# A change to a kernel

A Trainium2 kernel in raw Bass. Each change is traced through the code before it is run; then its result is given, and at the end why.

## The inputs

From the reference program:

~~~python
D_MODEL = 1024
BATCH = 1
SEQ = 256
DEPTH = 2
GRID_W = 64
CTX_LEN = 256
QBLK = 128
EPS = 1e-6
NEG_INF = -1e30
ROPE_DIM = 64
ROPE_BASE = 10000.0
N_MOD = 9
FFN_DIM = 2816
FFN_RES = 0.5
N_BRANCH = 3
DIFF_D = 64
DIFF_HEADS = D_MODEL // (2 * DIFF_D)
DIFF_V = 2 * DIFF_D
WIN_HEAD_DIM = 64
WIN_Q_HEADS = D_MODEL // WIN_HEAD_DIM
WIN_KV_HEADS = WIN_Q_HEADS // 4
WIN_GROUP = WIN_Q_HEADS // WIN_KV_HEADS
WINDOW = 128
WIN_SCALE = WIN_HEAD_DIM ** -0.5
MLA_HEADS = D_MODEL // 128
MLA_Q_RANK = 384
MLA_KV_RANK = 256
MLA_NOPE = 128
MLA_ROPE = ROPE_DIM
MLA_V = 128
MLA_SCALE = (MLA_NOPE + MLA_ROPE) ** -0.5
MIX_SPLITS = (
    DIFF_HEADS * 2 * DIFF_D,
    DIFF_HEADS * 2 * DIFF_D,
    DIFF_HEADS * DIFF_V,
    WIN_Q_HEADS * WIN_HEAD_DIM,
    WIN_KV_HEADS * WIN_HEAD_DIM,
    WIN_KV_HEADS * WIN_HEAD_DIM,
    MLA_Q_RANK,
    MLA_KV_RANK,
    MLA_ROPE,
    N_BRANCH * D_MODEL,
)
MIX_IN = sum(MIX_SPLITS)
_drawn_inputs = setup_inputs
def setup_inputs(seed: int = 0) -> dict:
    key = jax.random.key(seed)
    ks = jax.random.split(key, 19)
    nrm = lambda k, shape, scale: scale * jax.random.normal(k, shape, jnp.float32)
    return {
        'x': nrm(ks[0], (BATCH, SEQ, D_MODEL), 1.0),
        'c': nrm(ks[1], (BATCH, D_MODEL), 1.0),
        'ctx': nrm(ks[2], (BATCH, CTX_LEN, D_MODEL), 1.0),
        'c_ctx': nrm(ks[3], (D_MODEL,), 1.0),
        'ada_w': nrm(ks[4], (DEPTH, D_MODEL, N_MOD * D_MODEL), 0.3 * D_MODEL ** -0.5),
        'ada_b': nrm(ks[5], (DEPTH, N_MOD * D_MODEL), 0.02),
        'norm_g': 1.0 + nrm(ks[6], (DEPTH, 6, D_MODEL), 0.02),
        'ffn_w_in': nrm(ks[7], (DEPTH, 2, D_MODEL, 2 * FFN_DIM), D_MODEL ** -0.5),
        'ffn_w_out': nrm(ks[8], (DEPTH, 2, FFN_DIM, D_MODEL), FFN_DIM ** -0.5),
        'mix_w_in': nrm(ks[9], (DEPTH, D_MODEL, MIX_IN), D_MODEL ** -0.5),
        'diff_lambda': nrm(ks[10], (DEPTH, 4, DIFF_D), 0.1),
        'diff_subln_g': 1.0 + nrm(ks[11], (DEPTH, DIFF_V), 0.02),
        'win_sink': nrm(ks[12], (DEPTH, WIN_Q_HEADS), 0.5),
        'mla_q_norm_g': 1.0 + nrm(ks[13], (DEPTH, MLA_Q_RANK), 0.02),
        'mla_kv_norm_g': 1.0 + nrm(ks[14], (DEPTH, MLA_KV_RANK), 0.02),
        'mla_w_uq': nrm(ks[15], (DEPTH, MLA_Q_RANK, MLA_HEADS * (MLA_NOPE + MLA_ROPE)), MLA_Q_RANK ** -0.5),
        'mla_w_ukv': nrm(ks[16], (DEPTH, MLA_KV_RANK, MLA_HEADS * (MLA_NOPE + MLA_V)), MLA_KV_RANK ** -0.5),
        'branch_w': nrm(ks[17], (DEPTH, N_BRANCH, D_MODEL, D_MODEL), D_MODEL ** -0.5),
        'mix_w_out': nrm(ks[18], (DEPTH, D_MODEL, D_MODEL), D_MODEL ** -0.5),
    }
def setup_inputs(seed=0):
    import zlib
    import numpy as np
    out = dict(_drawn_inputs(seed))
    spreads = {}
    factors = {'norm_g': 5.389,
     'diff_lambda': 5.383,
     'diff_subln_g': 8.0,
     'win_sink': 8.0,
     'mla_q_norm_g': 8.0,
     'mla_kv_norm_g': 8.0}
    for name, (base, spread) in spreads.items():
        noise = np.random.default_rng([zlib.crc32(name.encode()), seed]).standard_normal(out[name].shape)
        drawn = base * np.exp(spread * noise) if base else spread * noise
        out[name] = jnp.asarray(drawn.astype(out[name].dtype))
    for name, factor in factors.items():
        out[name] = (out[name] * factor).astype(out[name].dtype)
    return out
~~~

## The kernel

This version passes the check below. Parts that the changes do not touch are left out, as marked.

~~~python
import itertools
from contextlib import ExitStack
import numpy as np
import concourse.bass as bass
from concourse import mybir
F32 = mybir.dt.float32
F32R = mybir.dt.float32r
ALU = mybir.AluOpType
ACT = mybir.ActivationFunctionType
AX_X = mybir.AxisListType.X
P = 128
D = 1024
KC = D // P
S = 256
T = 512
LAYERS = 2
FFN = 2816
FC = FFN // P
N_MOD = 9
GRID_W = 64
# ... lines 21 to 25 left out
QC, KVC = Q_RANK // P, KV_RANK // P
# ... lines 27 to 29 left out
SILU = "silu_and_others"
EXP_TANH = "exp_and_others"
RAW = 4
SPLIT = 2
BANKS = 2
# ... lines 35 to 48 stand in the diff
        self.c, self.step, self.i = c, step, i
    def plus(self, k):
        return Idx(self.c + k, self.step, self.i)
    def val(self, extra=0):
        if isinstance(self.i, int):
# ... lines 54 to 65 left out
def wait(eng, sem, value):
    if isinstance(value, int) and value <= 0:
        return
    eng.wait_ge(sem, value)
# ... lines 70 to 76 left out
class Phase:
    def __init__(self, kind, layer, src=None, tokens=None, first=0, iters=0, groups=0, tiles=0, adds=None,
                 sub=None, post=None, pre=None, vectors=(), per_tile=1, dst=None, cols=0, x=None,
                 kpg=0, mode=None, blocks=0, nq=0, r=0, inside=(), scale=1.0, side=(), after=None, span=None,
                 head=False, fresh=False, products=(), half=False):
        self.kind, self.layer, self.src, self.tokens, self.first = kind, layer, src, tokens, first
        self.iters, self.groups, self.tiles, self.adds = iters, groups, tiles, dict(adds or {})
        self.sub, self.post, self.pre, self.vectors = sub, post, pre, vectors
        self.per_tile, self.dst, self.cols, self.x, self.kpg = per_tile, dst, cols, x, kpg
        self.mode, self.blocks, self.nq, self.r, self.inside = mode, blocks, nq, r, inside
        self.scale, self.side, self.after = scale, side, after
        self.span = slice(*(span or (0, tokens)))
        self.head, self.fresh, self.products, self.halved = head, fresh, products, half
# ... lines 90 to 112 left out
def make_plan():
# ... lines 114 to 131 left out
        first_half.products = (add("y", layer, span=(S, T), **kw),)
# ... lines 133 to 139 left out
    for layer in range(LAYERS):
        last = layer == LAYERS - 1
        nq = S if last else T
        def ffn(sub, tokens, post, pre, head=None):
            made = vectors[(layer, sub)]
            first = 0
            if head:
                products = add("head", layer, src="ffn_in", sub=sub, tokens=S, iters=1, groups=HEAD, tiles=HEAD,
# ... lines 148 to 164 left out
        for half in range(2):
            products = (
# ... lines 167 to 215 left out
    for ph in plan:
        ph.g, ph.n, ph.half, ph.at, ph.heads = g, n, pairs, dict(at), heads
# ... lines 218 to 246 left out
    for ph in plan:
# ... lines 248 to 250 left out
    for ph in plan:
        ph.overlapped = id(ph) in insiders
    products = [ph for ph in plan if ph.iters]
    products[0].peel_first = True
    next(ph for ph in products if ph.kind == "rope").peel_first = True
    products[-1].peel_last = True
    return plan, g
def build(nc, io, silu_rows, x_kept, out):
    plan, all_groups = make_plan()
    lambda_init = [0.8 - 0.6 * float(np.exp(-0.3 * l)) for l in range(LAYERS)]
    with ExitStack() as ctx:
        def sb(name, shape, dt=F32):
            return ctx.enter_context(nc.sbuf_tensor(name, shape, dt))
# ... lines 264 to 269 left out
        cos = sb("cos", [P, S])
        sin = sb("sin", [P, S])
        ident = sb("ident", [P, P])
        mask = sb("mask", [P, 2, P])
# ... lines 274 to 279 left out
        mods = sb("mods", [P, LAYERS, N_MOD, KC, 2])
        ada_b = sb("ada_b", [P, LAYERS, N_MOD, KC, 2])
        norm_g = sb("norm_g", [P, LAYERS, 6, KC, 2])
        cvec = sb("cvec", [P, KC, 2])
        subg = sb("subg", [P, LAYERS])
        lat_g = sb("lat_g", [P, LAYERS, QC + KVC])
        dlam = sb("dlam", [64, LAYERS, 4])
# ... lines 287 to 290 left out
        sink = sb("sink", [P, LAYERS, 16])
# ... lines 292 to 302 left out
        def at(name, shape, offset, dt=F32):
            assert offset + int(np.prod(shape[1:])) * 4 <= arena_bytes, name
            return nc.alloc_sbuf_tensor_at(name, shape, dt, offset=arena_at + offset)
        KB = 1024
        shift_w = at("shift_w", [P, KC, D], 0)
        scale_w = at("scale_w", [P, KC, D], 32 * KB)
# ... lines 309 to 323 left out
        v_a = at("v_a", [P, 4, D], 32 * KB)
# ... lines 325 to 330 left out
        v_c = at("v_c", [P, 4, D], 56 * KB)
# ... lines 332 to 349 left out
        ident_r = at("ident_r", [P, P], 110 * KB, F32R)
        mask_r = at("mask_r", [P, 2, P], 110 * KB + 512, F32R)
        ps = ctx.enter_context(nc.psum_tensor("ps", [P, 8, 512], F32))
        def sem(name):
# ... lines 354 to 363 stand in the diff
        silu_rows_made = sem("silu_rows_made")
        silu_rows_stored = sem("silu_rows_stored")
        c_all_loaded = sem("c_all_loaded")
        c_spread = sem("c_spread")
        hi_ready = sem("hi_ready")
        lo_ready = sem("lo_ready")
        group_used = sem("group_used")
        bank_free = [sem(f"bank_free{b}") for b in range(HEAD)]
        first_shift = sem("first_shift")
        shifts_made = sem("shifts_made")
        ada_dot = sem("ada_dot")
        done = {name: sem(f"{name}_done") for name in (
# ... lines 376 to 379 left out
        rope_mul = sem("rope_mul")
        x_stored = sem("x_stored")
        x_back = sem("x_back")
        mask_rounded = sem("mask_rounded")
        tanh_made = sem("tanh_made")
        first_done = sem("first_done")
        acc_zero = sem("acc_zero")
        lam_sum = sem("lam_sum")
        lam_exp = sem("lam_exp")
        dve_step = sem("dve_step")
        stored = sem("stored")
        block = ctx.enter_context(nc.Block())
# ... lines 392 to 481 left out
        c_all = work[:, 0:4, :].rearrange("p c n -> p (c n)")
        products = work[:, 4:8, :].rearrange("p (s c) n -> p s (c n)", s=2)
# ... lines 484 to 513 left out
        def of_c(t, ph, b):
            pair, half = divmod(b, ph.nq // S)
# ... lines 516 to 526 left out
        def act_attention(act, ph):
# ... lines 528 to 539 left out
            def turned_copy(u, n):
# ... lines 541 to 543 left out
                act.activation(turned(ph, u, n)[:, 0:nk], ps[:, TURN, 0:nk], ACT.Copy).then_inc(done["pt"], 1)
# ... lines 545 to 599 left out
        def dve_attention(dve, ph, step):
# ... lines 601 to 616 left out
            def normalize(u):
# ... lines 618 to 621 left out
                if ph.mode == "a":
# ... lines 623 to 625 left out
                    dve.scalar_tensor_tensor(p0, p1, cf[:, e:e + 1], p0, ALU.mult, ALU.add).then_inc(done["prob"], 1)
# ... lines 627 to 631 left out
                dve.tensor_scalar(p1, p1, rc[:, e, 1:2], None, ALU.mult).then_inc(done["prob"], 1)
            def squares(b):
                dve.wait_ge(done["yraw"], base(ph, "yraw") + b + 1)
                for t in range(rows):
                    part = yraw[:, b % 2, t * P:(t + 1) * P]
                    step(dve.scalar_tensor_tensor(ya[:, b, 0:P], part, 1.0, part, ALU.mult, ALU.mult,
                                                  accum_out=ysum[:, b, t:t + 1]))
                sums, inverses = ysum[:, b, 0:rows], rch[:, b, 0:rows, 0]
                step(dve.tensor_tensor(sums, sums, inverses, ALU.mult))
                dve.tensor_tensor(sums, sums, inverses, ALU.mult).then_inc(done["ysq"], 1)
# ... lines 642 to 676 left out
        def pe_attention(pe, ph):
# ... lines 678 to 739 left out
            def turn_output(b):
# ... lines 741 to 743 left out
                for t in range(ph.nq // P):
                    cs = slice(t * P, (t + 1) * P)
                    last = pe.transpose(ps[:, TURN, cs], yraw[:, b % 2, cs], ident[:, :])
# ... lines 747 to 766 left out
        def pool_attention(pool, ph):
            nq = ph.nq
            yield
            for s in range(ph.steps):
                for b in ended(ph, s - 4):
# ... lines 772 to 774 left out
                    factors = yfac[:, b % 2, 0:rows].unsqueeze(2).to_broadcast([P, rows, P])
                    pool.tensor_tensor(part, part, factors, ALU.mult).then_inc(done["yscaled"], 1)
# ... lines 777 to 782 left out
        @block.sync
        def _(sp):
            sp.dma_start(cvec[:, :, :], io["cvec"]).then_inc(c_loaded, 16)
            sp.dma_start(c_all[:, :], io["c_rows"].to_broadcast([P, 2 * D])).then_inc(c_all_loaded, 16)
# ... lines 787 to 811 stand in the diff
                    g = Idx(ph.g + j, ph.groups, i)
                    wait(sp, lo_ready, g.val(1 - RAW))
                    src, n = source(ph, i, j)
                    sp.dma_start(raw[:, g.ring(RAW), 0:n], src).then_inc(raw_loaded[g.ring(RAW)], 16)
            for ph in plan:
# ... lines 817 to 819 left out
                elif ph.iters:
                    run(sp, ph, lambda i, ph=ph: group_loads(ph, i))
            for b in range(BATCHES):
                some = slice(b * KC // BATCHES, (b + 1) * KC // BATCHES)
                sp.wait_ge(done["x"], base(plan[-1], "x") + b + 1)
                sp.dma_start(out[:, some, :], x[:, some, 0:S]).then_inc(stored, 16)
            sp.wait_ge(stored, 16 * BATCHES)
        @block.gpsimd
        def _(pool):
# ... lines 829 to 836 left out
            def spill(ph):
                pool.wait_ge(done["x"], residual(ph, KC - 1))
                many = S if ph.layer == LAYERS - 1 else T
                pool.dma_start(x_kept[:, :, 0:many], x[:, :, 0:many]).then_inc(x_stored, 16)
            def load_ada(block):
                index = block.val()
                src = io["ada_rows"][index] if isinstance(index, int) else \
                    io["ada_rows"][bass.ds(index, 1)].rearrange("o p n -> (o p) n")
                slot = block.ring(ADA_RING)
                pool.dma_start(ada[:, slot, :], src).then_inc(ada_loaded[slot], 16)
            def spread_c(ph, first):
                pool.wait_ge(done["xlo"], base(ph, "xlo"))
                pool.wait_ge(silu_rows_stored, 16)
                pool.dma_start(c_all[:, :], silu_rows.to_broadcast([P, 2 * D])).then_inc(c_spread, 16)
# ... lines 851 to 853 left out
            def feed_modulation_vectors(ph):
                first = ada_order.index(ph.vectors[0]) * KC
                spread_c(ph, first)
                def body(i):
                    for j in range(ADA_RING):
                        block = Idx(first + j, ADA_RING, i)
                        pool.wait_ge(ada_dot, Idx(2 * (first + j + 1), 2 * ADA_RING, i).val())
                        load_ada(block.plus(ADA_RING))
                with pool.Fori(0, len(ph.vectors) * KC // ADA_RING - 1) as i:
                    body(i)
            def cosine(ph, i, j):
# ... lines 865 to 868 left out
                pool.tensor_tensor(acc[:, r.ring(2) * S:(r.ring(2) + 1) * S],
                                   tmp[:, r.ring(2), 0:S], cos[:, :], ALU.mult).then_inc(rope_mul, 1)
            def pool_tiles(region):
                for ph in region.inside:
                    if ph.kind == "latnorm":
                        for tick in range(ticks_of(ph)):
                            yield
                    else:
                        for j in range(ph.tiles):
                            yield
# ... lines 879 to 885 stand in the diff
            for ph in plan:
                if ph.kind == "ffn_in" and ph.vectors:
                    feed_modulation_vectors(ph)
                if ph.kind == "norm" and ph.halved:
                    for part in ph.products:
# ... lines 891 to 905 left out
                        for j in range(ph.tiles):
                            add_square(Idx(base(ph, "sq") + j, ph.tiles, i), j % 2, ph.span)
                    run(pool, ph, body)
                if ph.kind == "attn" and ph.mode == "a":
# ... lines 910 to 916 stand in the diff
                            block = side_block(ph, i * ph.tiles + j) if ph.side else None
                            if block is not None and side_start(ph) <= block < side_start(ph) + KC - ADA_RING:
                                pool.wait_ge(ada_dot, 2 * (block + 1))
                                load_ada(Idx(block + ADA_RING, 0, 0))
# ... lines 921 to 927 left out
        @block.scalar
        def _(act):
# ... lines 930 to 941 left out
            def inverse(bank, cols, width, stat, name="stat"):
# ... lines 943 to 945 left out
                act.activation(dst, ps[:, bank, cols], ACT.Ln, bias=eps[:, 0:1], scale=1.0 / width)\
# ... lines 947 to 959 left out
            def act_tile(ph, i, j):
# ... lines 961 to 979 left out
                elif ph.dst == "lat":
                    c = ph.first + j
                    if c == 0:
                        act.wait_ge(done["made"], base(ph, "made"))
                        act.activation(ident_r[:, :], ident[:, :], ACT.Copy)
                        act.activation(mask_r[:, :, :], mask[:, :, :], ACT.Copy).then_inc(mask_rounded, 1)
# ... lines 986 to 1052 left out
            def token_tiles(ph, i):
                dst = {"v_a": v_a, "v_b": v_b, "uv": v_c}[ph.src]
                act.wait_ge(group_used, last_group(ph, i, 0).val(1))
                for t in token_blocks(ph):
                    act.activation(dst[:, t, i * ph.cols:(i + 1) * ph.cols],
                                   ps[:, token_bank(ph, i, t), 0:ph.cols], ACT.Copy).then_inc(done["vk"], 1)
# ... lines 1059 to 1073 left out
            def normed_high(ph, c):
                l, sub = ph.pre
                act.wait_ge(done["scaled"], base(ph, "scaled") + c + 1)
                for s in streams(ph.span):
                    last = act.activation(xhi[:, c, sl(s)], work[:, c, sl(s)], ACT.Identity,
                                          bias=mods[:, l, 3 * sub, c, s:s + 1])
                last.then_inc(done["xhi"], 1)
            def act_norm(ph):
                inverse(HALF_STAT, ph.span, D, base(ph, "stat") + 1)
# ... lines 1083 to 1088 left out
                inverse(HALF_STAT, ph.span, D, base(ph, "stat") + 2)
                yield
                yield
                for c in range(0, KC, 2):
                    normed_high(ph, c)
                    normed_high(ph, c + 1)
                    yield
            use_table(SILU)
# ... lines 1097 to 1103 stand in the diff
                tk = ph.tokens
                if ph.kind == "norm" and ph.halved:
                    beside(act_norm(ph), itertools.chain(*[act_products(part) for part in ph.products]))
                elif ph.overlapped:
                    pass
                elif ph.kind == "norm":
                    if ph.post:
                        inverse(STAT, ph.span, D, base(ph, "stat") + 1)
                    if ph.pre:
                        for c in range(KC):
                            if ph.post:
                                act.wait_ge(done["x"], residual(ph, c))
                            elif c == 0:
                                act.wait_ge(x_loaded, 16)
                            if c < 2:
                                wait(act, done["acc"], base(ph, "acc"))
                            else:
                                act.wait_ge(done["xsum"], base(ph, "xsum") + c - 1)
                            act.activation(tmp[:, c % 2, 0:tk], x[:, c, 0:tk], ACT.Square)\
                               .then_inc(done["xsq"], 1)
# ... lines 1124 to 1131 stand in the diff
                    def body(i, ph=ph, tk=tk):
                        for j in range(2):
                            g = Idx(ph.g + 2 * j, ph.groups, i)
                            split_hi(g.plus(1))
# ... lines 1136 to 1138 left out
                            act.activation(tmp[:, 0, 0:tk], ps[:, a.ring(BANKS), 0:tk], ACT.Silu)\
# ... lines 1140 to 1148 left out
                elif ph.kind == "y":
                    use_table(LN_EXP)
                    if ph is lambda_beside:
                        act.wait_ge(lam_sum, 1)
                        act.activation(elam[:, :, :], ps[:, STAT, 0:2 * LAYERS].rearrange("p (l n) -> p l n", n=2),
# ... lines 1154 to 1194 left out
        def _(dve):
# ... lines 1196 to 1202 left out
            def step(ins):
                nonlocal steps
                ins.then_inc(dve_step, 1)
                steps += 1
                dve.wait_ge(dve_step, steps)
            def low(ph, c):
                tk = ph.tokens
                dve.wait_ge(done["mhi"], base(ph, "mhi") + c + 1)
                dve.scalar_tensor_tensor(mlo[:, c, 0:tk], merged[:, c, 0:tk], 0.5, mhi[:, c, 0:tk].bitcast(F32),
                                         ALU.mult, ALU.subtract).then_inc(done["mlo"], 1)
            def dve_tile(ph, i, j):
# ... lines 1214 to 1233 left out
                elif ph.kind == "ymerge":
# ... lines 1235 to 1241 left out
                    dve.scalar_tensor_tensor(dst, sig[:, j, 0:tk], 1.0, out, ALU.add, ALU.mult).then_inc(free, 1)
# ... lines 1243 to 1246 left out
            def dve_latnorm(ph):
                for t, (first, tk, width) in enumerate([(0, ph.tokens, Q_RANK), (QC, T, KV_RANK)]):
                    n = bank(ph, 0, t)
                    dve.wait_ge(done["lln"], base(ph, "lln") + t + 1)
                    dve.tensor_scalar(lsq[:, first, 0:tk], ps[:, n.ring(BANKS), 0:tk], -0.5 / width, -0.5 * EPS,
                                      ALU.mult, ALU.add).then_inc(bank_free[n.ring(BANKS)], 1)
                    yield
            def latents_scaled(ph):
# ... lines 1255 to 1260 left out
                def scaled(c, tk, dst):
                    dve.scalar_tensor_tensor(lat[:, c, 0:tk], lat[:, c, 0:tk], lat_g[:, ph.layer, c:c + 1], dst,
                                             ALU.mult, ALU.mult).then_inc(done["lt"], 1)
# ... lines 1264 to 1299 left out
            def dve_tiles(region):
                for ph in region.inside:
                    if ph.kind == "latnorm":
                        yield from dve_latnorm(ph)
                    else:
                        side = latents_scaled(ph.after) if ph.after else None
                        for j in range(ph.tiles):
                            for half in dve_tile(ph, 0, j):
# ... lines 1308 to 1341 stand in the diff
                                          dlam[:, l, 2 * n + 1:2 * n + 2], ALU.mult).then_inc(consts_made, 1)
                for l in range(LAYERS):
                    step(dve.tensor_scalar(subg[:, l:l + 1], subg[:, l:l + 1], 1.0 - lambda_init[l], None, ALU.mult))
                step(dve.tensor_scalar(nsink[:, :, :], sink[:, :, :], -1.0, None, ALU.mult))
            def residual_ready(ph):
                l, sub = ph.post
# ... lines 1348 to 1350 left out
            def gated(ph, c):
                dve.tensor_tensor(work[:, c, ph.span], work[:, c, ph.span], inv[:, ph.span], ALU.mult)\
# ... lines 1353 to 1357 left out
            def scaled(ph, c):
                l, sub = ph.pre
                for s in streams(ph.span):
                    last = dve.scalar_tensor_tensor(work[:, c, sl(s)], x[:, c, sl(s)],
                                                    mods[:, l, 3 * sub + 1, c, s:s + 1], inv[:, sl(s)],
                                                    ALU.mult, ALU.mult)
                last.then_inc(done["scaled"], 1)
            def normed_low(ph, c):
                l, sub = ph.pre
                dve.wait_ge(done["xhi"], base(ph, "xhi") + c + 1)
                for s in streams(ph.span):
                    last = dve.scalar_tensor_tensor(xlo[:, c, sl(s)], work[:, c, sl(s)],
                                                    mods[:, l, 3 * sub, c, s:s + 1],
                                                    xhi[:, c, sl(s)].bitcast(F32), ALU.add, ALU.subtract)
                last.then_inc(done["xlo"], 1)
            def residual_added(ph, b):
                many = [P, KC // BATCHES, S]
                dve.tensor_tensor(batch(work, ph, b), batch(work, ph, b),
                                  inv[:, ph.span].unsqueeze(1).to_broadcast(many), ALU.mult).then_inc(done["gated"], 1)
# ... lines 1377 to 1413 left out
            def ada_block(block):
                slot = block.ring(ADA_RING)
                dve.wait_ge(c_spread, 16 * spreads)
                dve.wait_ge(ada_loaded[slot], block.lap(ADA_RING, 1) * 16)
                for s in range(2):
# ... lines 1419 to 1422 left out
                    dve.scalar_tensor_tensor(products[:, s, :], ada[:, slot, :], 1.0, c_all[:, s * D:(s + 1) * D],
                                             ALU.mult, ALU.mult, accum_out=to).then_inc(ada_dot, 1)
# ... lines 1425 to 1433 left out
            def finish_vectors(ph):
# ... lines 1435 to 1437 left out
                span = slice(2 * (FIRST_ADA * KC + first), 2 * (FIRST_ADA * KC + last))
# ... lines 1439 to 1445 left out
            for ph in plan:
                tk = ph.tokens
                if ph.kind == "norm" and ph.halved:
                    beside(dve_norm(ph), itertools.chain(*[dve_products(part) for part in ph.products]))
                elif ph.overlapped:
                    pass
                elif ph.kind == "norm":
                    if ph.post:
                        newton(step, dve, base(ph, "inv") + 1, STAT, ph.span, D)
# ... lines 1455 to 1460 left out
                        for c in range(KC):
                            if c + 1 < KC:
                                gated(ph, c + 1)
                            added(ph, c)
# ... lines 1465 to 1479 stand in the diff
                elif ph.kind == "ffn_in":
                    def body(i, count, first, ph=ph, tk=tk):
                        for j in range(2):
                            g = Idx(ph.g + 2 * j, ph.groups, i)
# ... lines 1484 to 1489 left out
                            dve.tensor_tensor(tmp[:, 1, 0:tk], tmp[:, 0, 0:tk], ps[:, b.ring(BANKS), 0:tk],
                                              ALU.mult).then_inc(bank_free[b.ring(BANKS)], 1)
# ... lines 1492 to 1503 left out
                    start, block = 0, ada_order.index(ph.vectors[0]) * KC
                    while start < ph.iters:
# ... lines 1506 to 1509 left out
                        if end - start > 1:
                            with dve.Fori(start, end) as i:
                                body(i, count, block - start * count)
                        else:
                            body(start, count, block - start * count)
                        block += (end - start) * count
                        start = end
                    finish_vectors(ph)
                elif ph.kind == "y":
# ... lines 1519 to 1522 left out
                    if ph is lambda_beside:
                        dve.wait_ge(lam_exp, 1)
                        for l in range(LAYERS):
                            step(dve.scalar_tensor_tensor(lam[:, l:l + 1], elam[:, l, 1:2], lambda_init[l],
                                                          elam[:, l, 0:1], ALU.subtract, ALU.subtract))
                elif ph.kind in ("rope", "plain") and not ph.overlapped:
                    if 0 in ph.side:
                        spreads += 1
                    for i in range(ph.iters):
                        for j in range(ph.tiles):
                            for half in dve_tile(ph, i, j):
                                pass
                            block = side_block(ph, i * ph.tiles + j + 1) if ph.side else None
                            if block is not None:
                                ada_block(Idx(block, 0, 0))
# ... lines 1538 to 1560 left out
        @block.tensor
        def _(pe):
            def shift_products(blocks):
                pe.wait_ge(silu_c, 1)
                for block in blocks:
# ... lines 1566 to 1572 stand in the diff
            def stat(ph, before):
                wait(pe, done["refined"], base(ph, "inv") + before)
                wait(pe, done["pt"], base(ph, "pt"))
                pe.matmul(ps[:, STAT, 0:ph.tokens], ones[:, :], acc[:, 0:ph.tokens], start=True, stop=True)\
                  .then_inc(done["stat"], 1)
            def group_pieces(ph, j):
                if ph.src == "ffn_out":
                    tile, part = divmod(j, 3)
# ... lines 1581 to 1649 left out
            def token_products(ph, i, j):
# ... lines 1651 to 1655 left out
                for low in range(2):
# ... lines 1657 to 1659 left out
                    for t in blocks:
# ... lines 1661 to 1663 left out
                        for c in range(ph.kpg):
# ... lines 1665 to 1667 left out
                            cols = slice(c * ph.cols, (c + 1) * ph.cols)
                            tokens = slice(t * P, (t + 1) * P)
# ... lines 1670 to 1682 left out
            def pe_norm(ph):
                def total(parts):
                    for part in parts:
                        last = pe.matmul(ps[:, HALF_STAT, ph.span], ones[:, :], part, start=part is parts[0],
# ... lines 1687 to 1702 left out
            for ph in plan:
                if ph.kind == "norm" and ph.halved:
                    beside(pe_norm(ph), itertools.chain(*[pe_products(part) for part in ph.products]))
                elif ph.overlapped:
                    pass
                elif ph.kind == "norm":
# ... lines 1709 to 1716 stand in the diff
                            pe.wait_ge(done["xsq"], base(ph, "xsq") + c + 1)
# ... lines 1718 to 1724 stand in the diff
                elif ph.kind == "v":
                    wait(pe, done["exp"], base(ph, "exp"))
                    wait(pe, done["pt"], base(ph, "pt"))
                    wait(pe, done["yback"], base(ph, "yback"))
# ... lines 1729 to 1733 left out
                elif ph.iters and not ph.overlapped:
                    if ph is lambda_beside:
                        pe.wait_ge(consts_made, 2 + 2 * LAYERS)
                        pe.wait_ge(done["refined"], 1)
                        pe.matmul(ps[:, STAT, 0:2 * LAYERS], ones[0:64, :],
# ... lines 1739 to 1749 left out
def blocked(w):
    *lead, k, m = w.shape
    n = len(lead)
    w = w.reshape(*lead, k // P, P, m // P, P)
    w = w.transpose(*range(n), n + 2, n + 1, n, n + 3)
    return w.reshape(*lead, m // P, P, k)
def by_rows(w, cols, kpg):
    l, k, m = w.shape
    w = w.reshape(l, k // P // kpg, kpg, P, m // cols, cols)
    return w.transpose(0, 4, 1, 3, 2, 5).reshape(l, -1, P, kpg * cols)
def layout(x, c, ctx, c_ctx, ada_w, ada_b, norm_g, ffn_w_in, ffn_w_out, mix_w_in, diff_lambda, diff_subln_g,
           win_sink, mla_q_norm_g, mla_kv_norm_g, mla_w_uq, mla_w_ukv, branch_w, mix_w_out):
    L = LAYERS
    a = {}
# ... lines 1764 to 1774 stand in the diff
    ab = blocked(ffn_w_in).reshape(L, 2, 2, FC, P, D).transpose(0, 1, 3, 2, 4, 5)
    a["ffn_in"] = ab.reshape(L, 2, 2 * FC, P, D)
    a["ffn_out"] = blocked(ffn_w_out)
    cuts = np.cumsum([D, D, D, D, 256, 256, Q_RANK, KV_RANK, ROPE])
    aq, ak, av, bq, bk, bv, cq, ckv, ckr, gates = np.split(mix_w_in, cuts, axis=-1)
    a["qk_a"] = np.concatenate([blocked(aq), blocked(ak)], 1)
    a["v_a"] = by_rows(av, 512, 2)
    bq = bq.reshape(L, D, 2, 2, 4, 64).transpose(0, 1, 2, 4, 3, 5).reshape(L, D, D)
    a["qk_b"] = np.concatenate([blocked(bq), blocked(bk)], 1)
    a["v_b"] = by_rows(bv, 256, 4)
    a["c_lat"] = np.concatenate([blocked(cq), blocked(ckv), blocked(np.concatenate([ckr, ckr], -1))], 1)
    uq = mla_w_uq.reshape(L, Q_RANK, 8, 192)
    uq = np.concatenate([uq[..., :128].reshape(L, Q_RANK, D), uq[..., 128:].reshape(L, Q_RANK, 512)], -1)
    a["uq"] = blocked(uq).reshape(L, 6, 2, P, Q_RANK).transpose(0, 1, 3, 2, 4).reshape(L, 6, P, 2 * Q_RANK)
    ukv = mla_w_ukv.reshape(L, KV_RANK, 8, 256)
    uk = blocked(ukv[..., :128].reshape(L, KV_RANK, D))
    a["uk"] = uk.reshape(L, 4, 2, P, KV_RANK).transpose(0, 1, 3, 2, 4).reshape(L, 4, P, 2 * KV_RANK)
    a["uv"] = by_rows(ukv[..., 128:].reshape(L, KV_RANK, D), 512, 2)
    bw = branch_w.reshape(L, 3, D, D)
    win = bw[:, 1].reshape(L, 2, 2, 4, 64, D).transpose(0, 1, 3, 2, 4, 5).reshape(L, D, D)
    bw = np.stack([bw[:, 0], win, bw[:, 2]], 1)
    gates = gates.reshape(L, D, 3, D).transpose(0, 2, 1, 3)
    a["merge"] = np.stack([blocked(gates), blocked(bw)], 3).reshape(L, 3, 2 * KC, P, D)
    a["wo"] = blocked(mix_w_out)
    a["subg"] = diff_subln_g.T
    lat_g = np.concatenate([mla_q_norm_g, mla_kv_norm_g], -1)
    a["lat_g"] = lat_g.reshape(L, QC + KVC, P).transpose(2, 0, 1)
    a["dlam"] = diff_lambda.transpose(2, 0, 1)
    a["sink"] = win_sink.reshape(L, 2, 2, 4).transpose(0, 1, 3, 2).reshape(1, L * 16)
    token = np.arange(S)
    quarter = ROPE // 4
    freq = (1.0 / (np.float32(10000.0) ** (np.arange(quarter, dtype=np.float32) / np.float32(quarter))))
    freq = freq.astype(np.float32)
    row, col = (token // GRID_W).astype(np.float32), (token % GRID_W).astype(np.float32)
    angles = np.concatenate([freq[:, None] * row] * 2 + [freq[:, None] * col] * 2, 0).astype(np.float32)
    sign = np.where(np.arange(ROPE) // quarter % 2 == 0, -1.0, 1.0)[:, None].astype(np.float32)
    a["cos"] = np.concatenate([np.cos(angles)] * 2, 0).astype(np.float32)
    a["sin"] = np.concatenate([np.sin(angles) * sign] * 2, 0).astype(np.float32)
    a["ident"] = np.eye(P, dtype=np.float32)
    i = np.arange(P)
    later, earlier = i[None, :] > i[:, None], i[None, :] < i[:, None]
    a["mask"] = np.where(np.stack([later, earlier], 1), np.float32(NEG), np.float32(0.0)).astype(np.float32)
    return {name: np.ascontiguousarray(t) for name, t in a.items()}
def kernel(**inputs):
# ... lines 1819 to 1822 left out
    io = {name: nc.dram_tensor(f"in_{name}", t.shape, F32, kind="ExternalInput").ap()
# ... lines 1824 to 1831 left out
~~~

## The check

Each version is built for the chip and then run in the instruction-level simulator with its race detector on. The run must end, and the outputs must be finite and agree with the reference within bounds. A version can fail by a data race, a semaphore race, a deadlock, NaN or inf, wrong values, a read of memory that it has not written, or a refusal by the build. The simulator fills memory that was never written with NaN and refuses most reads of bytes that still belong to an earlier tile.

## Change 1, to the kernel above

~~~diff
--- before.py
+++ after.py
@@ -35,14 +35,14 @@
 SCORE, TURN, OUT = 2, 6, 7
 TOKEN_BANKS = {("v_b", 0): [2, 3], ("v_a", 0): [4, 5, 2, 3], ("v_b", 1): [4, 5], ("v_a", 1): [2, 3, 4, 5],
                ("uv", 0): [2, 3, 4, 5, 6, 7, 4, 5]}
-STAT, ADA_BANK = 6, 7
+STAT = 6
+SHIFT_BANKS = [2, 3, 4, 5]
 HALF_STAT = 7
 HEAD = 8
 BATCHES = 2
 GROUP = 1024
 FIRST_ADA = 2
 ADA_PAIR = 2
-PE_SHIFTS = KC - ADA_PAIR
 ADA_RING = 2
 class Idx:
     def __init__(self, c, step, i):
@@ -354,10 +354,11 @@
             return ctx.enter_context(nc.semaphore(name))
         raw_loaded = [sem(f"raw_loaded{s}") for s in range(RAW)]
         shift_w_loaded = [sem(f"shift_w_loaded{s}") for s in range(KC // ADA_PAIR)]
-        scale_w_loaded = [sem(f"scale_w_loaded{s}") for s in range(KC // ADA_PAIR)]
+        scale_w_loaded = [sem(f"scale_w_loaded{s}") for s in range(KC)]
         ada_loaded = [sem(f"ada_loaded{s}") for s in range(ADA_RING)]
         x_loaded = sem("x_loaded")
         c_loaded = sem("c_loaded")
+        biases_loaded = sem("biases_loaded")
         consts_loaded = sem("consts_loaded")
         consts_made = sem("consts_made")
         silu_c = sem("silu_c")
@@ -787,25 +788,18 @@
             def load_shift_w(pair):
                 some = slice(pair * ADA_PAIR, (pair + 1) * ADA_PAIR)
                 sp.dma_start(shift_w[:, some, :], io["shift_w"][pair]).then_inc(shift_w_loaded[pair], 16)
-            def load_scale_w(pair):
-                some = slice(pair * ADA_PAIR, (pair + 1) * ADA_PAIR)
-                sp.dma_start(scale_w[:, some, :], io["scale_w"][pair]).then_inc(scale_w_loaded[pair], 16)
-            load_scale_w(0)
-            load_shift_w(0)
-            load_scale_w(1)
+            def load_scale_w(block):
+                sp.dma_start(scale_w[:, block, :], io["scale_w"][block]).then_inc(scale_w_loaded[block], 16)
+            for block in range(KC // 2):
+                load_scale_w(block)
             sp.dma_start(x[:, :, :], io["x"]).then_inc(x_loaded, 16)
-            load_scale_w(2)
-            small = [(ada_b, "ada_b"), (norm_g, "norm_g"), (dlam, "dlam"), (subg, "subg"), (lat_g, "lat_g"),
-                     (cos, "cos"), (sin, "sin"), (ident, "ident"), (mask, "mask")]
-            for dst, name in small:
-                sp.dma_start(dst[tuple([slice(None)] * len(dst.shape))], io[name]).then_inc(consts_loaded, 16)
-            sp.dma_start(sink[:, :, :].rearrange("p l n -> p (l n)"),
-                         io["sink"].to_broadcast([P, LAYERS * 16])).then_inc(consts_loaded, 16)
-            load_shift_w(1)
-            load_scale_w(3)
-            load_shift_w(3)
-            load_shift_w(2)
-            sp.wait_ge(silu_rows_made, 1)
+            for block in range(KC // 2, KC):
+                load_scale_w(block)
+            sp.dma_start(ada_b[:, :, :, :, :], io["ada_b"]).then_inc(biases_loaded, 16)
+            sp.dma_start(norm_g[:, :, :, :, :], io["norm_g"]).then_inc(biases_loaded, 16)
+            for pair in range(KC // ADA_PAIR):
+                load_shift_w(pair)
+            sp.wait_ge(silu_rows_made, 2)
             sp.dma_start(silu_rows, c_all[0:1, :]).then_inc(silu_rows_stored, 16)
             def group_loads(ph, i):
                 for j in range(ph.groups):
@@ -879,7 +873,13 @@
                             if ph.kind == "rope":
                                 cosine(ph, 0, j)
                             yield
-            pool.wait_ge(x_loaded, 16)
+            pool.wait_ge(shift_w_loaded[-1], 16)
+            small = [(dlam, "dlam"), (subg, "subg"), (lat_g, "lat_g"), (cos, "cos"), (sin, "sin"), (ident, "ident"),
+                     (mask, "mask")]
+            for dst, name in small:
+                pool.dma_start(dst[tuple([slice(None)] * len(dst.shape))], io[name]).then_inc(consts_loaded, 16)
+            pool.dma_start(sink[:, :, :].rearrange("p l n -> p (l n)"),
+                           io["sink"].to_broadcast([P, LAYERS * 16])).then_inc(consts_loaded, 16)
             for j in range(ADA_RING):
                 load_ada(Idx(j, 0, 0))
             zeros = 0
@@ -910,7 +910,7 @@
                     interleave(ph, pool_attention(pool, ph), pool_tiles(ph))
                 if ph.kind == "rope" and not ph.overlapped:
                     if base(ph, "rope") == 0:
-                        pool.wait_ge(consts_loaded, 160)
+                        pool.wait_ge(consts_loaded, 128)
                     def body(i, ph=ph):
                         for j in range(ph.tiles):
                             cosine(ph, i, j)
@@ -1097,7 +1097,9 @@
             act.wait_ge(c_loaded, 16)
             act.activation(cvec[:, :, :], cvec[:, :, :], ACT.Silu).then_inc(silu_c, 1)
             act.wait_ge(c_all_loaded, 16)
-            act.activation(c_all[:, :], c_all[:, :], ACT.Silu).then_inc(silu_rows_made, 1)
+            for s in range(2):
+                row = c_all[:, s * D:(s + 1) * D]
+                act.activation(row, row, ACT.Silu).then_inc(silu_rows_made, 1)
             use_table(LN_EXP)
             act.wait_ge(consts_made, 2)
             for ph in plan:
@@ -1124,8 +1126,9 @@
                         inverse(STAT, ph.span, D, base(ph, "xsum") + KC, "xsum")
                         if not ph.post:
                             split_hi(Idx(0, 0, 0))
-                            act.wait_ge(shifts_made, 1)
                         for c in range(KC):
+                            if not ph.post:
+                                act.wait_ge(shifts_made, c // ADA_PAIR + 1)
                             normed_high(ph, c)
                 elif ph.kind == "ffn_in":
                     use_table(SILU)
@@ -1308,34 +1311,25 @@
                                 if side:
                                     next(side, None)
                                 yield
-            def first_dots(w, m, block):
-                for s in range(2):
-                    step(dve.scalar_tensor_tensor(products[:, s, :], w[:, block, :], 1.0,
-                                                  c_all[:, s * D:(s + 1) * D], ALU.mult, ALU.mult,
-                                                  accum_out=mods[:, 0, m, block, s:s + 1]))
             def first_scales():
-                dve.wait_ge(silu_rows_made, 1)
                 for block in range(KC):
-                    if block % ADA_PAIR == 0:
-                        dve.wait_ge(scale_w_loaded[block // ADA_PAIR], 16)
-                    first_dots(scale_w, 1, block)
-                dve.wait_ge(consts_loaded, 160)
+                    dve.wait_ge(scale_w_loaded[block], 16)
+                    for s in range(2):
+                        dve.wait_ge(silu_rows_made, s + 1)
+                        step(dve.scalar_tensor_tensor(products[:, s, :], scale_w[:, block, :], 1.0,
+                                                      c_all[:, s * D:(s + 1) * D], ALU.mult, ALU.mult,
+                                                      accum_out=mods[:, 0, 1, block, s:s + 1]))
+                dve.wait_ge(biases_loaded, 32)
                 step(dve.tensor_tensor(mods[:, 0, 1, :, :], mods[:, 0, 1, :, :], ada_b[:, 0, 1, :, :], ALU.add))
                 step(scale_or_gate(dve, 0, 1))
-            def last_shifts():
-                dve.wait_ge(shift_w_loaded[-1], 16)
-                for block in range(PE_SHIFTS, KC):
-                    first_dots(shift_w, 0, block)
-                dve.wait_ge(silu_rows_stored, 16)
-            def shifts_biased():
-                some = mods[:, 0, 0, PE_SHIFTS:KC, :]
-                step(dve.tensor_tensor(some, some, ada_b[:, 0, 0, PE_SHIFTS:KC, :], ALU.add))
-                dve.wait_ge(first_shift, PE_SHIFTS // ADA_PAIR)
-                src = ps[:, ADA_BANK, 0:2 * PE_SHIFTS].rearrange("p (c n) -> p c n", n=2)
-                dve.tensor_tensor(mods[:, 0, 0, 0:PE_SHIFTS, :], src, ada_b[:, 0, 0, 0:PE_SHIFTS, :], ALU.add)\
+            def shift_biased(pair):
+                some = slice(pair * ADA_PAIR, (pair + 1) * ADA_PAIR)
+                dve.wait_ge(first_shift, pair + 1)
+                src = ps[:, SHIFT_BANKS[pair], 0:2 * ADA_PAIR].rearrange("p (c n) -> p c n", n=2)
+                dve.tensor_tensor(mods[:, 0, 0, some, :], src, ada_b[:, 0, 0, some, :], ALU.add)\
                    .then_inc(shifts_made, 1)
-                dve.wait_ge(shifts_made, 1)
             def small_constants():
+                dve.wait_ge(consts_loaded, 128)
                 for l in range(LAYERS):
                     for n in range(2):
                         dve.tensor_tensor(dprod[:, l, n:n + 1], dlam[:, l, 2 * n:2 * n + 1],
@@ -1465,15 +1459,19 @@
                     if ph.pre:
                         newton(step, dve, base(ph, "inv") + (2 if ph.post else 1), STAT, ph.span, D)
                         if not ph.post:
-                            last_shifts()
+                            dve.wait_ge(silu_rows_stored, 16)
                         scaled(ph, 0)
                         scaled(ph, 1)
                         if not ph.post:
-                            shifts_biased()
+                            shift_biased(0)
                             split_lo(Idx(0, 0, 0))
                         for c in range(KC):
                             if c + 2 < KC:
                                 scaled(ph, c + 2)
+                                if not ph.post and c % ADA_PAIR == 0:
+                                    shift_biased(c // ADA_PAIR + 1)
+                            if not ph.post:
+                                dve.wait_ge(shifts_made, c // ADA_PAIR + 1)
                             normed_low(ph, c)
                     if not ph.post:
                         small_constants()
@@ -1566,7 +1564,8 @@
                     if block % ADA_PAIR == 0:
                         pe.wait_ge(shift_w_loaded[block // ADA_PAIR], 16)
                     for c in range(KC):
-                        last = pe.matmul(ps[:, ADA_BANK, 2 * block:2 * block + 2],
+                        pair, n = divmod(block, ADA_PAIR)
+                        last = pe.matmul(ps[:, SHIFT_BANKS[pair], 2 * n:2 * n + 2],
                                          shift_w[:, block, c * P:(c + 1) * P], cvec[:, c, :],
                                          start=c == 0, stop=c == KC - 1)
                 last.then_inc(first_shift, 1)
@@ -1709,8 +1708,6 @@
                     if ph.post:
                         pe.wait_ge(done["acc"], base(ph, "acc"))
                         stat(ph, 0)
-                    else:
-                        shift_products(range(ADA_PAIR))
                     if ph.pre:
                         wait(pe, done["refined"], base(ph, "inv") + (1 if ph.post else 0))
                         for c in range(KC):
@@ -1718,7 +1715,7 @@
                             pe.matmul(ps[:, STAT, 0:ph.tokens], ones[:, :], tmp[:, c % 2, 0:ph.tokens],
                                       start=c == 0, stop=c == KC - 1).then_inc(done["xsum"], 1)
                     if not ph.post:
-                        for first in range(ADA_PAIR, PE_SHIFTS, ADA_PAIR):
+                        for first in range(0, KC, ADA_PAIR):
                             shift_products(range(first, first + ADA_PAIR))
                 elif ph.kind == "attn":
                     interleave(ph, pe_attention(pe, ph), pe_tiles(ph))
@@ -1764,11 +1761,8 @@
     a["x"] = np.concatenate([x[0], ctx[0]], 0).T.reshape(KC, P, T).transpose(1, 0, 2)
     a["cvec"] = np.stack([c[0], c_ctx], -1).reshape(KC, P, 2).transpose(1, 0, 2)
     a["c_rows"] = np.concatenate([c[0], c_ctx])[None, :]
-    by_columns = blocked(ada_w[0][:, :D]).reshape(-1, ADA_PAIR, P, D).transpose(0, 2, 1, 3)
-    by_outputs = ada_w[0][:, :D].T.reshape(-1, ADA_PAIR, P, D).transpose(0, 2, 1, 3)
-    on_pe = PE_SHIFTS // ADA_PAIR
-    a["shift_w"] = np.concatenate([by_columns[:on_pe], by_outputs[on_pe:]], 0)
-    a["scale_w"] = ada_w[0][:, D:2 * D].T.reshape(-1, ADA_PAIR, P, D).transpose(0, 2, 1, 3)
+    a["shift_w"] = blocked(ada_w[0][:, :D]).reshape(-1, ADA_PAIR, P, D).transpose(0, 2, 1, 3)
+    a["scale_w"] = ada_w[0][:, D:2 * D].T.reshape(-1, P, D)
     a["ada_rows"] = ada_w.transpose(0, 2, 1).reshape(-1, P, D)[FIRST_ADA * KC:]
     a["ada_b"] = np.repeat(ada_b.reshape(L, N_MOD, KC, P).transpose(3, 0, 1, 2)[..., None], 2, -1)
     a["norm_g"] = np.repeat(norm_g.reshape(L, 6, KC, P).transpose(3, 0, 1, 2)[..., None], 2, -1)
~~~

### Trace

1. The hunks in order:
- Constants: `ADA_BANK` (bank 7) and `PE_SHIFTS` go; `SHIFT_BANKS = [2, 3, 4, 5]` comes in.
- Semaphores: `scale_w_loaded` grows from 4 to 8, and `biases_loaded` is new.
- SP: eight one-block `scale_w` loads; `ada_b` and `norm_g` on `biases_loaded`; four `shift_w` pairs; the silu store waits for 2.
- Pool: waits `shift_w_loaded[-1]` in place of `x_loaded`, then issues seven small loads and `sink` on `consts_loaded`.
- Pool rope: threshold 160 becomes 128.
- Act: silu of `c_all` in two halves; `shifts_made` waited per pair.
- DVE: `first_scales` waits per block, the `shift_w` dots go, and `shift_biased(pair)` is new.
- DVE norm: waits `silu_rows_stored`; four `shift_biased` calls are interleaved.
- PE: `shift_products` writes one bank per pair; all four calls follow the statistics.
- Layout: `shift_w` is all `blocked`; `scale_w` becomes (8, 128, 1024).

2. Layout. `scale_w` is `ada_w[0][:, D:2*D].T.reshape(-1, P, D)`. Row 128·block+p is output p of the block, over all 1024 inputs. `io["scale_w"][block]` is [128, 1024] and `scale_w[:, block, :]` has the same shape. The dot with `c_all[:, s*D:(s+1)*D]` gives the [P, 1] column `mods[:, 0, 1, block, s:s+1]`. For `shift_w`, `blocked` gives (8, P, 1024) with the partition being the inner k and column c·128+m; regrouped it is (4, P, 2, 1024). PE uses `shift_w[:, block, c * P:(c + 1) * P]` against `cvec[:, c, :]`, a [128,128] by [128,2] product over chunk c. Blocks 6 and 7, formerly stored by outputs for DVE, are now stored by columns and consumed by PE. Values agree.

3. Counts. `consts_loaded` receives dlam, subg, lat_g, cos, sin, ident, mask and sink: 8 × 16 = 128, matching both waits. `biases_loaded` receives 2 × 16 = 32, matching `dve.wait_ge(biases_loaded, 32)`. Each shared semaphore is waited only at its full total, so the partial counts of DMAs in flight cannot satisfy it early. Each `scale_w_loaded[block]` gets one DMA, and so does each `shift_w_loaded[pair]`.

4. Can a constant be read before it is loaded, now that the loads are late? `norm_g` and `ada_b` are first read in `first_scales`, after the 32 wait. `shift_biased` reads `ada_b` later on the same DVE. `dlam`, `subg` and `sink` are read in `small_constants`, whose first line now waits 128. Later DVE readers of sin and `lat_g` follow it. Pool `cosine` is preceded by its own 128 wait at the first rope. Act reads `ident` and `mask` after `act.wait_ge(done["made"], base(ph, "made"))` in a latent tile, long after the DVE phase. The lambda matmul waits `consts_made` at 2 + 2·LAYERS, and those increments come from `small_constants`. Closed for every printed reader.

5. The silu halves. Act increments `silu_rows_made` to 1 after row 0 and to 2 after row 1. DVE block 0, s=0 waits 1 and reads columns 0 to 1023; s=1 waits 2 and reads 1024 to 2047. SP stores `c_all[0:1, :]` only after 2. `c_all` is `work[:, 0:4, :]`, so `scaled(ph, 0)` would overwrite the store's source; `dve.wait_ge(silu_rows_stored, 16)` stands before it. `products` is `work[:, 4:8, :]`, written through `step`, so every dot is complete before `scaled(ph, 4)`.

6. PSUM. Pair 0 writes bank 2 columns 0:2 then 2:4. The second block's `start` clears written bits over the bank, but the first group is already finished and its data stays, as the Trainium skill's PSUM page says only bits are cleared. Pair 1 goes to bank 3, pair 2 to 4, pair 3 to 5. While DVE reads `ps[:, SHIFT_BANKS[pair], 0:2 * ADA_PAIR]` of pair k, the shift matmuls that PE can still be writing are of pairs above k, in other banks. The statistics are in bank 6, already finished on PE, so Act or DVE reading `STAT` meets no PE write there. Could a bank 2 to 5 write of a later phase hit a pending read? The first `ffn_in` uses `ring(BANKS)`, banks 0 and 1. Its matmuls use xlo, which DVE produces after those reads. Closed; the slice of 4 columns viewed as 2 × 2 also matches `ada_b[:, 0, 0, some, :]`.

7. Increments and order. The last matmul of each call increments `first_shift` to 1, 2, 3, 4. The PSUM page's statement that matmuls complete in program order makes value pair+1 cover every matmul of that pair. DVE alone increments `shifts_made`, 1 to 4, on a strict FIFO engine, and the waiter value is c // 2 + 1.

8. Deadlock trace of the first norm.
- PE no longer starts with shifts; it waits `xsq`, sums eight chunks, then does pairs 0 to 3, each waiting only a DMA that SP issues with no wait in front.
- Act does the squares, the inverse, `split_hi`, then waits `shifts_made` 1.
- DVE finishes newton and the store wait, does `scaled` 0 and 1, then `shift_biased(0)` waits `first_shift` 1. That depends on neither Act's next wait nor later work of DVE, so `shifts_made` becomes 1.
- `split_lo` needs the high split that Act issued before its wait.
- c=0: `scaled(2)`, `shift_biased(1)`, wait 1, `normed_low(0)` needs xhi 1, which Act can give.
- c=1: `scaled(3)`, wait 1, `normed_low(1)`.
- c=2: `scaled(4)`, `shift_biased(2)`, wait 2.
- c=4: `scaled(6)`, `shift_biased(3)`, wait 3.
- c=5: `scaled(7)`, wait 3.
- c=6 and 7: no scaled, wait 4, already supplied at c=4.
No cycle appears.

9. Is the same-engine read of `mods` safe? `normed_low` takes `mods[:, l, 3 * sub, c, s:s + 1]` as a pointer scalar that `shift_biased` wrote. The Vector page warns such a read can be stale without a semaphore. `dve.wait_ge(shifts_made, c // ADA_PAIR + 1)` stands before each one, and Act has its counterpart before `normed_high`.

10. Early Act writes. Formerly every shift matmul had finished before any `xhi` write; now Act writes `xhi[:, 0]` while PE may still read `shift_w` of pair 3, in arena bytes 24 to 32 KiB. Does `xhi` share those bytes? Its allocation is left out. `scale_w` is fully consumed before either operand is written, so only the `shift_w` range matters. This remains the one point that the printed lines do not settle; no printed allocation shows an overlap.

11. Pool. `shift_w_loaded[-1]` depends on nothing Pool does. `load_ada` now starts later, which only weakens overlap. Pool does not read x there; `spill` waits `done["x"]`. SWDGE handles the plain copies and the broadcast source. Five more semaphores are small against the 256 on the core, of which some are reserved. No printed line still uses `ADA_BANK`, `PE_SHIFTS` or `first_dots`.

12. Weighing: counts, layout, banks and waits all agree. The riskiest new access is the per-pair read of a shift bank while PE fills the next; separate banks and `dve.wait_ge(first_shift, pair + 1)` close it. The remaining doubt is the unseen placement of `xhi`. The forecast is a pass.

Verdict before the run: it passes the check (chance of passing: 84 in 100).

### Result

The version passed the check.

## Why change 1 passed

A near version failed with a data race:

~~~text
PsumBankConflict: PSUM bank conflict (core 0): DVE READ(ps) and the earlier PE WRITE(ps) both use PSUM bank 7, partitions 0-31, and nothing orders them: the earlier instruction is PE instruction #40 and engine DVE is only synchronized with PE instructions through #24.
Prior Instruction I-11554 :  PE Matmult out=[dt.float32@ps_set+3590:[[4096, 128], [1, 2]]] in=[dt.float32@cvec_set+14:[[16, 128], [1, 2]], dt.float32@shift_w_49_set+3968:[[8192, 128], [1, 128]]] start_tensor_calc=False stop_tensor_calc=True tile_size=(128, 128) tile_position=(0, 0)  update:S[first_shift]++1
[cut]
~~~

From that version to this one:

~~~diff
--- before.py
+++ after.py
@@ -36,5 +36,6 @@
 TOKEN_BANKS = {("v_b", 0): [2, 3], ("v_a", 0): [4, 5, 2, 3], ("v_b", 1): [4, 5], ("v_a", 1): [2, 3, 4, 5],
                ("uv", 0): [2, 3, 4, 5, 6, 7, 4, 5]}
-STAT, ADA_BANK = 6, 7
+STAT = 6
+SHIFT_BANKS = [2, 3, 4, 5]
 HALF_STAT = 7
 HEAD = 8
@@ -1325,5 +1326,5 @@
                 some = slice(pair * ADA_PAIR, (pair + 1) * ADA_PAIR)
                 dve.wait_ge(first_shift, pair + 1)
-                src = ps[:, ADA_BANK, 2 * some.start:2 * some.stop].rearrange("p (c n) -> p c n", n=2)
+                src = ps[:, SHIFT_BANKS[pair], 0:2 * ADA_PAIR].rearrange("p (c n) -> p c n", n=2)
                 dve.tensor_tensor(mods[:, 0, 0, some, :], src, ada_b[:, 0, 0, some, :], ALU.add)\
                    .then_inc(shifts_made, 1)
@@ -1564,5 +1565,6 @@
                         pe.wait_ge(shift_w_loaded[block // ADA_PAIR], 16)
                     for c in range(KC):
-                        last = pe.matmul(ps[:, ADA_BANK, 2 * block:2 * block + 2],
+                        pair, n = divmod(block, ADA_PAIR)
+                        last = pe.matmul(ps[:, SHIFT_BANKS[pair], 2 * n:2 * n + 2],
                                          shift_w[:, block, c * P:(c + 1) * P], cvec[:, c, :],
                                          start=c == 0, stop=c == KC - 1)
~~~

The easiest place to break was `shift_biased(pair)`, which lets DVE read one pair's sums while PE goes on with the next. `dve.wait_ge(first_shift, pair + 1)` covers only that pair. `SHIFT_BANKS[pair]` keeps the later pairs out of the bank being read: they go to banks 3, 4 and 5 while pair 0 is read in bank 2.

The near version put all pairs in `ADA_BANK`, bank 7. The printed output offset 3590 is 7 × 512 + 6, column 6, which is block 3, and `cvec_set+14` is c = 7. So PE #40 is the last matmul of pair 1. Eight statistics matmuls plus 16 for pair 0 make #24, the point DVE had reached through `first_shift` 1; 16 more make #40. The DVE read is thus very likely pair 0's `src`. Its columns 0 to 3 are disjoint from pair 1's 4 to 7, yet the bank is the same.

The deciding rule is in the message and on the Trainium skill's PSUM page: two engines' accesses to one bank and quadrant must be ordered, whatever the columns. That page measures such collisions as an error on trn2, so the near version's hazard is real there; neither version was run on a chip.

The trace in hindsight. The forecast was right. Step 6 decided it, with step 7 for the counts.
Step 6, "Its matmuls use xlo, which DVE produces after those reads": chunks 0 and 1 precede `shift_biased(2)`, and chunks 0 to 3 precede `shift_biased(3)`; only chunks 4 to 7 follow all four reads.
Step 4, "those increments come from `small_constants`", holds for 2·LAYERS of them only; the lambda matmul's wait at 2 + 2·LAYERS asks for the other two as well, so the order it argues for stands.
Step 8, "each waiting only a DMA": `shift_products` first does `pe.wait_ge(silu_c, 1)`, which Act supplies early, so no cycle arises.
Step 10, "may still read `shift_w` of pair 3" is too narrow: after `shifts_made` 1, pairs 1 to 3 may be pending, bytes 8 to 32 KiB. Its doubt over `xhi` rested on left-out allocation; the pass settles it for the simulator only. Step 6's claim on `ffn_in` banks also leaned on left-out lines.

To carry over. When a wait for a whole batch of matmuls is split into waits per part, check that the parts still being written lie in other PSUM banks or quadrants than the part being read; disjoint columns are not enough.
